# A change to a kernel

A Trainium2 kernel in raw Bass. Each change is traced through the code before it is run; then its result is given, and at the end why.

## The inputs

From the reference program:

~~~python
D_MODEL = 1024
BATCH = 1
SEQ = 512
DEPTH = 1
D_CONV = D_MODEL // 2
CONV_W = 3
D_RWKV = D_MODEL // 2
HEAD_SIZE = 64
N_HEADS = D_RWKV // HEAD_SIZE
DECAY_LORA = 64
ICLR_LORA = 64
GATE_LORA = 128
GN_EPS = 64e-5
D_FF = 2816
RMS_EPS = 1e-6
COLS_A = 3 * D_CONV
COLS_B = 3 * D_RWKV + DECAY_LORA + ICLR_LORA + GATE_LORA
COLS_G = 2 * D_MODEL
COLS_IN = COLS_A + COLS_B + COLS_G
SPLIT_B = [D_RWKV, 2 * D_RWKV, 3 * D_RWKV, 3 * D_RWKV + DECAY_LORA, 3 * D_RWKV + DECAY_LORA + ICLR_LORA]
_first_inputs = first_inputs
_narrow_inputs = first_inputs
DEPTH_2 = 2
GRID_W = 64
MIX_WIDTH = 2 * D_MODEL
FOURIER_WIDTH = MIX_WIDTH // 2
N_FOURIER_GROUPS = 4
FOURIER_GROUP = FOURIER_WIDTH // N_FOURIER_GROUPS
ATTN_WIDTH = MIX_WIDTH - FOURIER_WIDTH
HEAD_DIM = 128
N_Q_HEADS = ATTN_WIDTH // HEAD_DIM
N_KV_HEADS = 2
Q_PER_KV = N_Q_HEADS // N_KV_HEADS
KV_WIDTH = N_KV_HEADS * HEAD_DIM
Q_BLOCK = 128
ROPE_THETA = 10000.0
ROPE_AXIS_DIM = HEAD_DIM // 2
N_RNN_BLOCKS = 16
def setup_inputs(seed=0):
    out = dict(first_inputs(seed))
    for name, value in second_inputs(seed + 1).items():
        if name != "x":
            out[name + "_2"] = value
    return out
def setup_inputs(seed=0):
    import zlib
    import numpy as np
    out = dict(_drawn_inputs(seed))
    spreads = {}
    factors = {'even_norm_2': 8.0,
     'even_w_in_2': 5.885,
     'fourier_w_2': 5.977,
     'q_gain_2': 8.0,
     'k_gain_2': 8.0,
     'even_w_out_2': 5.898,
     'odd_norm_2': 64.0,
     'odd_w_in_2': 26.776,
     'conv_w_2': 27.6,
     'conv_b_2': 64.0,
     'gate_a_w_2': 64.0,
     'gate_a_b_2': 64.0,
     'gate_x_w_2': 60.144,
     'gate_x_b_2': 64.0,
     'rglru_lambda_2': 64.0,
     'odd_w_out_2': 26.592,
     'final_norm_2': 8.091}
    for name, (base, spread) in spreads.items():
        noise = np.random.default_rng([zlib.crc32(name.encode()), seed]).standard_normal(out[name].shape)
        drawn = base * np.exp(spread * noise) if base else spread * noise
        out[name] = __import__('jax').numpy.asarray(drawn.astype(out[name].dtype))
    for name, factor in factors.items():
        out[name] = (out[name] * factor).astype(out[name].dtype)
    return out
~~~

## The kernel

This version passes the check below. Parts that the changes do not touch are left out, as marked.

~~~python
from contextlib import ExitStack
import concourse.bass as bass
from concourse import mybir
ACT = mybir.ActivationFunctionType
ALU = mybir.AluOpType
AX_X = mybir.AxisListType.X
F32 = mybir.dt.float32
FR = mybir.dt.float32r
I32 = mybir.dt.int32
I8 = mybir.dt.int8
P = 128
T = 512
D = 1024
KD = D // P
KF = 2816 // P
BLK = 8
HEADS, HS = 8, 64
NJ = HEADS * HS // P
CH = 128
NCH = T // CH
EPS_RMS, EPS_GN = 1e-6, 64e-5
LEVELS = 7
QT = T // P
NRB = 16
INV_SQRT_E = 0.6065306597126334
COLS = {}
# ... lines 27 to 36 left out
NCOLS = _at
N_UP, N_DOWN = 2 * KF, KF
N_MIX, N_CONV, N_GATES, N_MERGE, N_WO = 14, 12, 16, 8, 8
K0, R0, V0 = 2, 6, 10
V_BANKS = (5, 6, 0, 1)
BONUS, ROOTS = (4, 5, 6, 3), (2, 3, 6, 7)
GATES = 4
N_PAIR, N_QK, N_HALF, N_RNN = 16, 10, 8, 32
NBLOCKS = 2 * (N_UP + N_DOWN) + N_MIX + N_CONV + N_GATES + N_MERGE + N_WO + N_PAIR + N_QK + 2 + 8 + 2 * N_HALF + N_RNN + 16
def col(par, name, i=0, n=1):
    return par[:, bass.ds(COLS[name] + i, n)]
def tile(buf, i):
    return buf[:, bass.ds(i, 1), :].rearrange("p a t -> p (a t)")
class Chain:
    def __init__(self, eng, sem):
        self.eng, self.sem, self.base, self.k, self.at = eng, sem, 0, 0, None
    def link(self, ins):
        ins.then_inc(self.sem, 1)
        self.k += 1
        self.eng.wait_ge(self.sem, self.base + self.k if self.at is None else self.at + (self.base + self.k))
    def enter(self, i, per):
        self.base, self.k, self.per, self.at = self.base + self.k, 0, per, i * per
    def leave(self, trips):
        assert self.k == self.per, (self.k, self.per)
        self.base, self.k, self.at = self.base + trips * self.per, 0, None
def program(nc, gate_store, xT, wstream, params, mats, masks, lora, gup, rope, dft_c, dft_s, fw, fw_mid, rgates, outT):
    with ExitStack() as ctx:
        def sb(name, shape, dt=F32, on=ctx):
            return on.enter_context(nc.sbuf_tensor(name, shape, dt))
        def sem(name):
            return ctx.enter_context(nc.semaphore(name))
        ps = ctx.enter_context(nc.psum_tensor("ps", [P, 8, T], F32))
# ... lines 69 to 72 left out
        par = sb("par", [P, NCOLS])
        mat = sb("mat", [P, 5, P])
        ones, bones, ident, perm, spread = (mat[:, k, :] for k in range(5))
        lev8 = sb("lev8", [P, LEVELS, 2, P], I8)
        tri8 = sb("tri8", [P, 4, P], I8)
        sq = sb("sq", [P, 2, T])
# ... lines 79 to 107 left out
            mix = sb("mix", [P, 14, T], F32, a)
            wd = sb("wd", [P, NJ, T], F32, a)
            kk = sb("kk", [P, NJ, T], F32, a)
# ... lines 111 to 116 left out
            dif = sb("dif", [P, 2, T], F32, a)
            kroot = sb("kroot", [P, NJ, T], F32, a)
        lora_s, gup_s = tok[:, 0, :], tok[:, 1, :]
# ... lines 120 to 169 left out
        v_chain = sem("vector_chain")
# ... lines 171 to 175 left out
        def x_at(k):
            return KD * (k - 1 if k < 5 else k)
        def h_at(k):
            return KD * (k if k < 3 else k - 1)
        ffn = [{q: sem(f"ffn{k}_{q}") for q in ("g", "u", "silu", "t", "hi", "hid")} for k in range(2)]
        mx_s = {q: sem(f"mixer_{q}") for q in (
            "small_loaded", "ya", "raw", "mix", "lora_in", "lora_mm", "lora_ev", "kk_sq", "kk_done", "kk_w", "gd", "gsig",
            "spilled_0", "spilled_1", "refilled_0", "refilled_1")}
# ... lines 184 to 227 left out
            def split(s):
                nc.gpsimd.tensor_scalar(w_hi[:, s, :], w_raw[:, s, :], 1.0, 0.0, ALU.mult, ALU.add).then_inc(w_hi_done, 1)
            def rest(s):
                nc.gpsimd.tensor_tensor(w_lo[:, s, :], w_raw[:, s, :], w_hi[:, s, :].bitcast(F32), ALU.subtract
                                        ).then_inc(w_split, 1)
# ... lines 233 to 246 left out
        def _(pe):
            mm = nc.tensor.matmul
            def mm3(out, s, k, hi, lo, start, stop, n=P):
                w = slice(k * n, (k + 1) * n)
                mm(out, w_hi[:, s, w], hi, start=start, stop=False)
                mm(out, w_hi[:, s, w], lo, start=False, stop=False)
                return mm(out, w_lo[:, s, w], hi, start=False, stop=stop)
            def dense(n, s, bank, hi, lo):
                pe.wait_ge(w_split, n + 1)
                for k in range(BLK):
                    last = mm3(ps[:, bank, :], s, k, hi[:, k, :], lo[:, k, :], k == 0, k == BLK - 1)
                last.then_inc(w_done, 1)
            def sum_squares(k):
                pe.wait_ge(nrm["acc"], (KD - 1) * (k + 1))
                mm(ps[:, 7, :], ones, root[:, 0, :], start=True, stop=True).then_inc(nrm["ss"], 1)
            def dense_third(n, sums):
                pe.wait_ge(w_split, n + 1)
                for k in range(BLK):
                    if k == BLK // 2:
                        sums()
                    last = mm3(ps[:, 2, :], 0, k, h_hi[:, k, :], h_lo[:, k, :], k == 0, k == BLK - 1)
                last.then_inc(w_done, 1)
            def dense_first(k, n):
                def high(s, m):
                    w = slice(m * P, (m + 1) * P)
                    mm(ps[:, s, :], w_hi[:, s, w], h_hi[:, m, :], start=(m == 0), stop=False)
                    mm(ps[:, s, :], w_lo[:, s, w], h_hi[:, m, :], start=False, stop=False)
                def low(s, m):
                    return mm(ps[:, s, :], w_hi[:, s, m * P:(m + 1) * P], h_lo[:, m, :], start=False, stop=(m == KD - 1))
# ... lines 276 to 288 left out
                last.then_inc(w_done, 1)
            def residual(name, nk, hi, lo, ready, base=0, free=(), between=None):
                def step(n, s, k, start, stop):
                    pe.wait_ge(ready, k + (base + 1))
                    pe.wait_ge(w_split, n + 1)
                    for m in range(KD):
                        last = mm3(ps[:, m, :], s, m, tile(hi, k), tile(lo, k), start, stop)
                        if stop and m < KD - 1:
                            last.then_inc(s_bank, 1)
                    last.then_inc(w_done, 1)
                f = first[name]
                if between is None:
                    for k in range(2):
                        step(f + k, k, k, k == 0, False)
                else:
                    for k in range(2):
                        pe.wait_ge(ready, k + (base + 1))
# ... lines 306 to 309 left out
                    for k in range(2):
# ... lines 311 to 313 left out
                        last.then_inc(w_done, 1)
                with pe.Fori(0, nk // 2 - 2) as i:
                    for s in range(2):
                        step(2 * i + (f + 2 + s), s, 2 * i + (2 + s), False, False)
                for k in range(nk - 2, nk):
                    step(f + k, k % 2, k, False, k == nk - 1)
            def ffn_up(k, name):
                q = ffn[k]
                f = first[name]
                dense_first(2 * k, f)
                dense_third(f + 2, lambda: sum_squares(2 * k))
                dense(f + 3, 1, 3, h_hi, h_lo)
                with pe.Fori(0, KF // 2 - 1) as i:
                    for s in range(4):
                        pe.wait_ge(q["u"] if s % 2 else q["g"], 2 * i + (s // 2 + 1))
                        dense(4 * i + (f + 4 + s), s % 2, s, h_hi, h_lo)
            pe.wait_ge(s_mat, 16)
            ffn_up(0, "up0")
            pe.wait_ge(ffn[0]["u"], KF)
            residual("down0", KF, hid_hi, hid_lo, ffn[0]["hid"])
            f = first["mix"]
            dense_first(1, f)
            dense_third(f + 2, lambda: sum_squares(1))
            dense(f + 3, 1, 3, h_hi, h_lo)
            for s in range(2):
                pe.wait_ge(mx_s["raw"], s + 1)
                dense(f + 4 + s, s, s, h_hi, h_lo)
            with pe.Fori(0, N_MIX // 2 - 3) as i:
                for s in range(2):
                    pe.wait_ge(mx_s["raw"], 2 * i + (s + 5))
                    dense(2 * i + (f + 6 + s), s, s, h_hi, h_lo)
            pe.wait_ge(mx_s["small_loaded"], 32)
            pe.wait_ge(mx_s["lora_in"], 3)
            pe.wait_ge(nrm["root"], 2)
            for n in range(4 * NJ):
                kind, j = n // NJ, n % NJ
                w = slice(j * P, (j + 1) * P)
                if kind == 2:
                    pe.wait_ge(mx_s["kk_sq"], j + 1)
                if n >= 6:
                    pe.wait_ge(mx_s["lora_ev"], n - 5)
                a, b = ((lora_s[0:64, w], sq[0:64, 0, :]), (lora_s[64:128, w], tmp[64:128, 0, :]),
                        (bones, dif[:, j % 2, :]), (gup_s[:, w], sq[:, 1, :]))[kind]
                mm(ps[:, 2 + n % 6, :], a, b, start=True, stop=True).then_inc(mx_s["lora_mm"], 1)
            f = first["conv"]
            pe.wait_ge(mx_s["raw"], N_MIX)
            for n in range(N_CONV):
                if n == 2:
                    pe.wait_ge(mx_s["lora_ev"], 4 * NJ)
                if n >= 6 and n % 3 == 0:
                    pe.wait_ge(mx_s["ya"], n // 3 - 1)
                dense(f + n, n % 2, n % 6, h_hi, h_lo)
            f = first["gates"]
            def dense_part(n, s, bank, half):
                if half == 0:
                    pe.wait_ge(w_split, n + 1)
                for k in range(4 * half, 4 * half + 4):
                    last = mm3(ps[:, bank, :], s, k, h_hi[:, k, :], h_lo[:, k, :], k == 0, k == BLK - 1)
                if half == 1:
                    last.then_inc(w_done, 1)
            def chunk(c):
                pe.wait_ge(rw["ops"], c + 1)
                pe.wait_ge(rw["vc"], c + 1)
                for q, src in enumerate((bc, kc_, root)):
                    for j in range(NJ):
                        w = slice(j * P, (j + 1) * P)
                        a = src[:, j, :] if q < 2 else root[:, 0, w]
                        last = nc.tensor.transpose(ps[:, q, w], a, ident)
                    last.then_inc(rw["tr"], 1)
                for h in range(HEADS):
                    j, p0 = h // 2, HS * (h % 2)
                    pp = slice(p0, p0 + HS)
                    bank = 4 + h % 4
                    if h >= 4:
                        pe.wait_ge(rw["sc"], HEADS * c + (h - 3))
                    mm(ps[:, bank, 0:256], bc[pp, j, :], ar[pp, j, :, :].rearrange("p a t -> p (a t)"), start=True, stop=True)
# ... lines 390 to 397 left out
                for l in range(LEVELS):
                    for g in range(2):
                        if l >= 1:
                            pe.wait_ge(rw["xx"], 4 * LEVELS * c + (4 * (l - 1) + 2 * g + 2))
                        for h in range(4 * g, 4 * g + 4):
                            last = mm(ps[:, g, (h % 4) * P:(h % 4 + 1) * P], scores[:, h, 0, :],
                                      xx[:, h, 0, :] if l else ident, start=True, stop=True)
                        last.then_inc(rw["t1mm"], 1)
                    if l == 0:
# ... lines 407 to 451 left out
                if type(c) is int:
                    pe.wait_ge(rw["y"], 2 * NCH)
                    for j in range(NJ):
                        mm(ps[:, j, :], bones, wd[:, j, :], start=True, stop=True).then_inc(po["mean"], 1)
                    pe.wait_ge(rw["s"], NCH + 1)
                    for j in range(NJ):
                        pe.wait_ge(po["rk"], j + 1)
                        if j == NJ - 1:
                            pe.wait_ge(po["yc"], NJ)
                        mm(ps[:, BONUS[j], :], bones, mix[:, K0 + j, :], start=True, stop=True).then_inc(po["bonus"], 1)
                    for j in range(NJ):
                        pe.wait_ge(po["sq"], j + 1)
# ... lines 464 to 473 left out
            def merge_a(n, s):
                pe.wait_ge(w_split, n + 1)
                for k in range(NJ):
                    mm3(ps[:, 4 * s, :], s, k, ya_hi[:, k, :], ya_lo[:, k, :], k == 0, k == NJ - 1)
            def merge_b(s, ready=None):
                for k in range(NJ):
                    if ready is not None:
                        pe.wait_ge(ready, k + 1)
                    last = mm3(ps[:, 4 * s + 1, :], s, NJ + k, yb_hi[:, k, :], yb_lo[:, k, :], k == 0, k == NJ - 1)
                last.then_inc(w_done, 1)
            def merge(n, s):
                merge_a(n, s)
                merge_b(s)
# ... lines 487 to 507 left out
            def pairs(name, ls, gs, behind_norm):
# ... lines 509 to 517 left out
                with pe.Fori(0, 3) as i:
                    for s in range(4):
                        pe.wait_ge(gs if s % 2 else ls, 2 * i + (s // 2 + 1))
                        dense(4 * i + (f + 4 + s), s % 2, s, h_hi, h_lo)
            pairs("pair0", ev["l0"], ev["g0"], True)
# ... lines 523 to 525 left out
            def channels(g):
                for t in range(QT):
                    if g >= 1:
                        pe.wait_ge(ev["chan"], QT * (g - 1) + t + 1)
                    for k in range(2):
                        last = mm(ps[:, t, 0:257], left[:, 2 * g + k, t * P:(t + 1) * P], dftc[:, k, :],
                                  start=(k == 0), stop=(k == 1))
                    last.then_inc(ev["chmm"], 1)
            def tokens(g):
                pe.wait_ge(ev["chan"], QT * (g + 1))
                if g >= 1:
                    pe.wait_ge(ev["fmix"], g)
                for part in range(2):
                    for t in range(QT):
                        last = mm(ps[:, 4, :], chan[:, t, P * part:P * part + P], dfts[:, part * QT + t, :],
                                  start=(part == 0 and t == 0), stop=(part == 1 and t == QT - 1))
                last.then_inc(ev["sqmm"], 1)
            def mixed(g):
                pe.wait_ge(ev["fmix"], g + 1)
                for e in range(2):
                    if g >= 1:
                        pe.wait_ge(ev["t"], 2 * g - 1 + e)
                    mm(ps[:, 6 + e, :], fws[:, (2 * g) * 2 + e, :], fmix[:, g, 0:T], start=True, stop=False)
                    mm(ps[:, 6 + e, :], fws[:, (2 * g + 1) * 2 + e, :], fmix[:, g, T:0:-1], start=False, stop=False)
                    mm(ps[:, 6 + e, :], fw128[0:4, 2 * g + e, :], ymid[0:4, :], start=False, stop=True
                       ).then_inc(ev["fwmm"], 1)
# ... lines 552 to 568 left out
            def project(n, s):
                if type(n) is not int or n >= 2:
                    pe.wait_ge(at["raw"], n - 1)
                dense(n + f, s, s, h_hi, h_lo)
            def sum_head(u):
                pe.wait_ge(at["sq"], u + 1)
                if type(u) is not int or u >= 1:
                    pe.wait_ge(at["root"], u)
                mm(ps[:, 2, :], ones, sq[:, 0, :], start=True, stop=True).then_inc(at["ssmm"], 1)
            def swap_halves(u, s):
                pe.wait_ge(at["qn"], u + 1)
                if type(u) is not int or u >= 1:
                    pe.wait_ge(at["qk"], u)
                mm(ps[:, 3, :], perm, qn[:, s, :], start=True, stop=True).then_inc(at["rot"], 1)
# ... lines 583 to 590 left out
            for t in range(QT):
                last = nc.tensor.transpose(ps[:, 4, t * P:(t + 1) * P], rinv[:, 0, t * P:(t + 1) * P], ident)
            last.then_inc(ev["col"], 1)
            f = first["v"]
            pe.wait_ge(at["raw"], 10)
# ... lines 596 to 609 left out
            def score(v, g):
                pe.wait_ge(at["qr"], v + 1)
                if type(v) is not int or v >= 1:
                    pe.wait_ge(at["exp"], QT * v)
                for t in range(QT):
                    mm(ps[:, 4 + t, :], qr[:, g, t * P:(t + 1) * P], left[:, g, :], start=True, stop=True).then_inc(at["smm"], 1)
            def head_gate(v, s, bank=3):
                if type(v) is not int or v >= 1:
                    pe.wait_ge(at["ag"], v)
                dense(v + first["ag"], s, bank, h_hi, h_lo)
            def turn(v, g):
                for t in range(QT):
                    pe.wait_ge(at["prob"], QT * v + (t + 1))
                    if type(v) is not int or QT * v + t >= 2:
                        pe.wait_ge(at["pt"], QT * v + (t - 1))
                    for k in range(QT):
                        last = nc.tensor.transpose(ps[:, t % 2, k * P:(k + 1) * P], prob[:, g, t, k * P:(k + 1) * P], ident)
                    last.then_inc(at["tr"], 1)
            def weigh(v, g):
                pe.wait_ge(at["pt"], QT * v + QT)
                if type(v) is not int or v >= 1:
                    pe.wait_ge(at["t"], v)
                for t in range(QT):
                    last = mm(ps[:, 2, :], vt[:, t, g * P:(g + 1) * P], probT[:, t, :], start=(t == 0), stop=(t == QT - 1))
                last.then_inc(at["pv"], 1)
            def head(v, g):
                score(v, g)
                head_gate(v, g)
                turn(v - 1, 1 - g)
                weigh(v - 1, 1 - g)
# ... lines 640 to 651 left out
            def last_head(k):
                if k == 0:
                    turn(7, 1)
                else:
                    weigh(7, 1)
                    pe.wait_ge(at["t"], HEADS)
            residual("eo1", KD, z_hi, z_lo, at["z"], free=(3, 4, 5, 6, 7), between=last_head)
            f = first["rnn"]
            def gates(b, s):
                pe.wait_ge(rg[f"w{s}"], 8 * b + (16 - 8 * s))
                pe.wait_ge(rg["xc"], b + 1)
                if type(b) is not int or b >= 1:
                    pe.wait_ge(rg["ri"], 4 * b)
                for k in range(4):
                    last = mm(ps[:, 4 + k, :], rg_w[:, s, k, :], xc[:, s, :], start=True, stop=True)
                last.then_inc(rg["gmm"], 1)
# ... lines 668 to 690 left out
            def last_gates(k):
                if k == 0:
                    gates(NRB - 1, 1)
                else:
                    pe.wait_ge(rg["ri"], 4 * NRB)
                    pe.wait_ge(rg["g"], NRB)
# ... lines 697 to 699 left out
        def _(act):
            A = nc.scalar.activation
            own = Chain(act, a_chain)
            def norm(k, where, g=None):
                def x_stands(m):
                    if k > 0:
                        act.wait_ge(nrm["x"], x_at(k) + m + 1)
                    elif m % 2 == 0:
                        act.wait_ge(s_x[m // 2], 16)
                        act.wait_ge(s_par, 16)
                if where == "h":
                    for m in range(KD):
                        x_stands(m)
                        A(h_hi[:, m, :], x[:, m, :], ACT.Copy, scale=col(par, g, m)).then_inc(nrm["hi"], 1)
                for m in range(KD):
                    if where != "h":
# ... lines 716 to 719 left out
                act.wait_ge(nrm["ss"], k + 1)
                A(root[:, 0, :], ps[:, 7, :], ACT.Sqrt, bias=col(par, "eps_rms"), scale=1.0 / D).then_inc(nrm["root"], 1)
            def two_norms():
                for m in range(KD):
                    act.wait_ge(nrm["x"], x_at(3) + m + 1)
                    A(h_hi[:, m, :], x[:, m, :], ACT.Copy, scale=gain2[:, m:m + 1]).then_inc(nrm["hi"], 1)
                for k in (3, 4):
                    for m in range(KD):
                        if k == 4 or m >= 2:
                            act.wait_ge(nrm["acc"], (KD - 1) * k + (max(1, m - 2) if m >= 2 else m - 1))
                        A(sq[:, m % 2, :], x[:, m, :], ACT.Square, scale=1.0 if k == 3 else col(par, "final_norm", m)
                          ).then_inc(nrm["sq"], 1)
                act.wait_ge(nrm["ss"], 4)
                A(tmp[:, 0, :], ps[:, 7, :], ACT.Sqrt, bias=col(par, "eps_rms"), scale=1.0 / D).then_inc(nrm["root"], 1)
                act.wait_ge(nrm["ss"], 5)
                A(root[:, 0, :], ps[:, 6, :], ACT.Sqrt, bias=eps2[:], scale=1.0 / D).then_inc(nrm["root"], 1)
            def ffn_up(k, name):
                q = ffn[k]
                with act.Fori(0, KF // 2) as i:
                    for s in range(2):
                        act.wait_ge(q["g"], 2 * i + (s + 1))
                        A(gate_s[:, s, :], gate_s[:, s, :], ACT.Silu).then_inc(q["silu"], 1)
                        act.wait_ge(q["t"], 2 * i + (s + 1))
                        act.sem_inc(s_act_pass, 1)
                        nc.scalar.copy(tile(hid_hi, 2 * i + s), hid_t[:, s, :]).then_inc(q["hi"], 1)
            act.wait_ge(rg["lexp"], 1)
            A(lam[:, 1, :], lam[:, 0, :], ACT.Exp, scale=-1.0).then_inc(rg["lexp"], 1)
            norm(0, "h", "ffn1_norm")
            ffn_up(0, "up0")
            act.wait_ge(w_done, first["mix"])
            act.dma_start(lora_s, lora).then_inc(mx_s["small_loaded"], 16)
            act.dma_start(gup_s, gup).then_inc(mx_s["small_loaded"], 16)
            norm(1, "h", "mix_norm")
            act.wait_ge(mx_s["mix"], 2)
            A(sq[0:64, 0, :], mix[0:64, 0, :], ACT.Tanh).then_inc(mx_s["lora_in"], 1)
            nc.scalar.copy(tmp[64:128, 0, :], mix[64:128, 0, :]).then_inc(mx_s["lora_in"], 1)
            A(sq[:, 1, :], mix[:, 1, :], ACT.Sigmoid).then_inc(mx_s["lora_in"], 1)
            for n in range(4 * NJ):
                kind, j = n // NJ, n % NJ
                act.wait_ge(mx_s["lora_mm"], n + 1)
                bank = ps[:, 2 + n % 6, :]
                if kind == 0:
                    A(wd[:, j, :], bank, ACT.Sigmoid, bias=col(par, "w0", j)).then_inc(mx_s["lora_ev"], 1)
                elif kind == 1:
                    A(bb[:, j, :], bank, ACT.Sigmoid, bias=col(par, "a0", j)).then_inc(mx_s["lora_ev"], 1)
                elif kind == 2:
                    A(kroot[:, j, :], bank, ACT.Sqrt).then_inc(mx_s["lora_ev"], 1)
                else:
                    nc.scalar.copy(gg[:, j, :], bank).then_inc(mx_s["lora_ev"], 1)
            act.wait_ge(mx_s["lora_ev"], NJ)
            for j in range(NJ):
                A(wd[:, j, :], wd[:, j, :], ACT.Exp, scale=-INV_SQRT_E).then_inc(mx_s["kk_w"], 1)
            def chunk_inputs(c):
                if type(c) is not int or c >= 1:
                    act.wait_ge(rw["umm"], c)
                nc.scalar.copy(root[:, 0, :].rearrange("p (j t) -> p j t", j=NJ),
                               mix[:, V0:V0 + NJ, bass.ds(c * CH, CH)]).then_inc(rw["vc"], 1)
                if type(c) is int and c == 0:
                    act.wait_ge(mx_s["ya"], NJ)
                for h in range(HEADS):
                    for z in range(2):
                        last = nc.scalar.copy(xx[:, h, z, :], ident)
                last.then_inc(rw["reset"], 1)
            def gate_tile(c, n):
                act.wait_ge(mx_s["gd"], GATES * c + (n + 1))
                A(mix[:, n % 2, :], mix[:, n % 2, :], ACT.Sigmoid).then_inc(mx_s["gsig"], 1)
                act.wait_ge(mx_s["gsig"], GATES * c + (n + 1))
                act.dma_start(gate_store[bass.ds(GATES * c + n, 1)].rearrange("a p t -> p (a t)"), mix[:, n % 2, :]
                              ).then_inc(mx_s[f"spilled_{n % 2}"], 16)
            def chunk(c, follows=True):
                for q in range(3):
                    act.wait_ge(rw["tr"], 3 * c + (q + 1))
                    nc.scalar.copy(tok[:, q, :], ps[:, q, :]).then_inc(rw["tok"], 1)
                for l in range(1, LEVELS):
                    for g in range(2):
                        act.wait_ge(rw["t1mm"], 2 * LEVELS * c + (2 * l + g + 1))
                        nc.scalar.copy(t1[:, 4 * g:4 * g + 4, :].rearrange("p h t -> p (h t)"), ps[:, g, :]).then_inc(rw["t1"], 1)
                    if l == 1:
                        gate_tile(c, 0)
                act.wait_ge(rw["rhsmm"], c + 1)
                rhs = sq[:, 0, :].rearrange("p (j e v) -> p e j v", j=NJ, e=2)
                for e in range(2):
                    last = nc.scalar.copy(rhs[:, e], ps[:, 2 + e, 0:256].rearrange("p (j v) -> p j v", j=NJ))
                last.then_inc(rw["rhs"], 1)
                act.wait_ge(rw["umm"], c + 1)
                nc.scalar.copy(sq[:, 1, :], ps[:, 0, :]).then_inc(rw["u"], 1)
                gate_tile(c, 1)
                if follows:
                    chunk_inputs(c + 1)
                gate_tile(c, 2)
                if not follows:
                    for j in range(NJ):
                        act.wait_ge(po["yc"], j + 1)
                        A(kk[:, j, :], wd[:, j, :], ACT.Square).then_inc(po["sq"], 1)
                    act.wait_ge(rw["s"], NCH + 1)
                    for s in range(2):
# ... lines 816 to 820 left out
                    act.wait_ge(po["var"], 1)
                    A(bb[:, 0, :], ps[:, 0, :], ACT.Sqrt, bias=col(par, "eps_gn"), scale=1.0 / HS).then_inc(po["root"], 1)
                gate_tile(c, 3)
            chunk_inputs(0)
            with act.Fori(0, NCH - 1) as c:
                chunk(c)
            chunk(NCH - 1, follows=False)
# ... lines 828 to 832 left out
            def merge(m, s, more):
                act.wait_ge(po["mg_t"], m + 1)
                act.sem_inc(s_act_pass, 1)
                nc.scalar.copy(tile(mg_hi, m), mt[:, s, 1, :]).then_inc(po["mg_hi"], 1)
                if more:
                    act.dma_start(sga[:, s], gate_store[bass.ds(2 * m + 4, 2)].rearrange("a p t -> p a t")
                                  ).then_inc(mx_s[f"refilled_{s}"], 16)
            with act.Fori(0, KD // 2 - 1) as i:
                for s in range(2):
                    merge(2 * i + s, s, True)
# ... lines 843 to 852 left out
            def pairs(gs, rs):
                with act.Fori(0, 4) as i:
                    for s in range(2):
                        act.wait_ge(gs, 2 * i + (s + 1))
                        act.sem_inc(s_act_pass, 1)
                        A(tile(right, 2 * i + s), tile(right, 2 * i + s), ACT.Silu).then_inc(rs, 1)
# ... lines 859 to 872 left out
            def square_head(u):
                if type(u) is not int or u >= 1:
                    act.wait_ge(at["ssmm"], u)
                act.wait_ge(at["raw"], u + 1)
                act.sem_inc(s_act_pass, 1)
                A(sq[:, 0, :], tile(left, u), ACT.Square).then_inc(at["sq"], 1)
            def root_head(u):
                act.wait_ge(at["ssmm"], u + 1)
                if type(u) is not int or u >= 1:
                    act.wait_ge(at["qn"], u)
                A(root[:, 0, :], ps[:, 2, :], ACT.Sqrt, bias=col(par, "eps_rms"), scale=1.0 / P).then_inc(at["root"], 1)
            square_head(0)
            with act.Fori(0, 9) as i:
# ... lines 886 to 888 left out
            def copy_turned(v):
                if type(v) is not int or v >= 1:
                    act.wait_ge(at["pv"], v)
                for t in range(QT):
                    act.wait_ge(at["tr"], QT * v + (t + 1))
                    nc.scalar.copy(probT[:, :, t * P:(t + 1) * P], ps[:, t % 2, :].rearrange("p (k t) -> p k t", k=QT)
                                   ).then_inc(at["pt"], 1)
            def z_part(v):
                act.wait_ge(at["t"], v + 1)
                act.sem_inc(s_act_pass, 1)
                nc.scalar.copy(tile(z_hi, v), tmp[:, 1, :]).then_inc(at["hi"], 1)
            def exps(v, g):
                if type(v) is not int or v >= 2:
                    act.wait_ge(at["tr"], QT * v - QT)
                for t in range(QT):
                    act.wait_ge(at["max"], QT * v + (t + 1))
                    A(prob[:, g, t, :], ps[:, 4 + t, :], ACT.Exp, bias=mx[:, 16 * g + t:16 * g + t + 1], scale=P ** -0.5,
                      accum_out=mx[:, 16 * g + 4 + t:16 * g + 5 + t]).then_inc(at["exp"], 1)
            def silu(v, g):
                act.wait_ge(at["ag"], v + 1)
                A(right[:, g, :], right[:, g, :], ACT.Silu).then_inc(at["silu"], 1)
            def head(v, g):
                exps(v, g)
                copy_turned(v - 1)
                z_part(v - 1)
                silu(v, g)
# ... lines 915 to 926 left out
            def block_gates(b, s, acquire):
                act.wait_ge(rg["gmm"], b + 1)
                if acquire:
                    act.wait_ge(rg["y"], b - 1)
                for k in range(4):
                    name, d = ("gate_a_b_2", "gate_x_b_2")[k % 2], k // 2
                    A(ri[:, s, k, :], ps[:, 4 + k, :], ACT.Sigmoid, bias=col(par, name, b + 16 * d)).then_inc(rg["ri"], 1)
                act.dma_start(rg_w[:, s], rgates[bass.ds(b + 2, 1)].rearrange("a p k q -> p (a k) q")
                              ).then_inc(rg[f"w{s}"], 16)
# ... lines 936 to 953 left out
            def pair_values(b):
                for s in range(2):
                    act.wait_ge(rg["t"], b + (s + 1))
                    act.sem_inc(s_act_pass, 1)
                    nc.scalar.copy(tile(y_hi, b + s), th[:, s, 1, :]).then_inc(rg["hi"], 1)
# ... lines 959 to 971 left out
        def _(dve):
            V = nc.vector
            own = Chain(dve, v_chain)
            def norm(k, where, g):
                if where == "h":
                    for m in range(KD):
                        dve.wait_ge(nrm["hi"], h_at(k) + m + 1)
                        rest_of_h(m, g)
                sum_up(k)
                if where != "h":
                    done = s_out_t if where == "out" else nrm["x"]
                    for m in range(KD):
                        V.scalar_tensor_tensor(out=x[:, m, :], in0=x[:, m, :], scalar=col(par, g, m),
                                               in1=rinv[:, 0, :], op0=ALU.mult, op1=ALU.mult).then_inc(done, 1)
            def rest_of_h(m, g):
                V.scalar_tensor_tensor(out=h_lo[:, m, :], in0=x[:, m, :],
                                       scalar=gain2[:, m:m + 1] if g == "gain2" else col(par, g, m),
                                       in1=h_hi[:, m, :].bitcast(F32), op0=ALU.mult, op1=ALU.subtract
                                       ).then_inc(nrm["h"], 1)
            def sum_up(k):
                sum_tiles(k)
                dve.wait_ge(nrm["root"], k + 1)
                own.link(V.reciprocal(rinv[:, 0, :], root[:, 0, :]))
            def sum_tiles(k):
                for m in range(1, KD):
                    dve.wait_ge(nrm["sq"], KD * k + m + 1)
                    if m >= 2:
                        dve.wait_ge(nrm["acc"], (KD - 1) * k + m - 1)
                    V.tensor_tensor(root[:, 0, :], sq[:, 0, :] if m == 1 else root[:, 0, :], sq[:, m % 2, :], ALU.add
                                    ).then_inc(nrm["acc"], 1)
            def sum_both():
                sum_tiles(3)
                dve.wait_ge(nrm["acc"], (KD - 1) * 4)
                dve.wait_ge(nrm["sq"], KD * 4 + 1)
                own.link(V.scalar_tensor_tensor(out=tmp[:, 1, :], in0=root[:, 0, :], scalar=EPS_RMS, in1=sq[:, 0, :],
                                                op0=ALU.mult, op1=ALU.add))
                for m in range(1, KD):
                    dve.wait_ge(nrm["sq"], KD * 4 + m + 1)
                    dve.wait_ge(nrm["acc"], (KD - 1) * 4 + m - 1)
                    V.tensor_tensor(tmp[:, 1, :], tmp[:, 1, :], sq[:, m % 2, :], ALU.add).then_inc(nrm["acc"], 1)
                dve.wait_ge(nrm["root"], 5)
                own.link(V.reciprocal(rinv[:, 0, :], root[:, 0, :]))
            def finish_norm_3():
                dve.wait_ge(nrm["root"], 4)
                own.link(V.reciprocal(tmp[:, 0, :], tmp[:, 0, :]))
                for m in range(KD):
                    V.scalar_tensor_tensor(out=x[:, m, :], in0=x[:, m, :], scalar=col(par, "final_norm", m),
                                           in1=tmp[:, 0, :], op0=ALU.mult, op1=ALU.mult).then_inc(nrm["x"], 1)
                dve.wait_ge(nrm["x"], x_at(4) + KD)
            def divided(out, bank):
                return V.tensor_tensor(out, ps[:, bank, :], rinv[:, 0, :], ALU.mult)
            def ffn_up(k, name):
                q, f = ffn[k], first[name]
                with dve.Fori(0, KF // 2) as i:
                    own.enter(i, 0)
                    for s in range(2):
# ... lines 1028 to 1038 left out
                        dve.wait_ge(q["hid"], m + 1)
                    own.leave(0)
            BANKS = {1: 0, 2: 1, 3: 2, 5: 3, 6: 4, 7: 5}
            def add_to_x(k, until, scale, g=None):
                for m in range(KD):
                    if m < KD - 1:
                        dve.wait_ge(s_bank, (KD - 1) * BANKS[k] + m + 1)
                    else:
                        dve.wait_ge(w_done, until)
                    V.scalar_tensor_tensor(out=x[:, m, :], in0=ps[:, m, :], scalar=scale, in1=x[:, m, :],
                                           op0=ALU.mult, op1=ALU.add).then_inc(nrm["x"], 1)
                if g is not None:
                    for m in range(KD):
                        n = {3: 4, 6: 5}.get(k, k)
# ... lines 1053 to 1055 left out
            lm = par[:, COLS["rglru_lambda_2"]:COLS["rglru_lambda_2"] + 32]
            own.link(V.tensor_scalar(lam[:, 0, :], lm, -1.0, None, ALU.mult))
            own.link(V.tensor_tensor(lam[:, 0, :], lam[:, 0, :], lm, ALU.max))
            dve.sem_inc(rg["lexp"], 1)
            dve.wait_ge(rg["lexp"], 2)
            own.link(V.tensor_scalar(lam[:, 2, :], lam[:, 1, :], 2.0, None, ALU.add))
            own.link(V.reciprocal(lam[:, 2, :], lam[:, 2, :]))
            own.link(V.tensor_tensor(lam[:, 2, :], lam[:, 2, :], lam[:, 1, :], ALU.mult))
            own.link(V.tensor_tensor(lam[:, 3, :], lam[:, 2, :], lam[:, 2, :], ALU.mult))
            own.link(V.tensor_scalar(lam[:, 4, :], lam[:, 3, :], 1.0 / 17, 1.0 / 15, ALU.mult, ALU.add))
            for k in (13, 11, 9, 7, 5, 3, 1):
                own.link(V.tensor_tensor(lam[:, 4, :], lam[:, 4, :], lam[:, 3, :], ALU.mult))
                own.link(V.tensor_scalar(lam[:, 4, :], lam[:, 4, :], 1.0 / k, None, ALU.add))
            own.link(V.tensor_tensor(lam[:, 4, :], lam[:, 4, :], lam[:, 2, :], ALU.mult))
            own.link(V.tensor_scalar(lam[:, 5, :], lm, -1.0, 0.0, ALU.mult, ALU.max))
            own.link(V.scalar_tensor_tensor(out=lam[:, 5, :], in0=lam[:, 4, :], scalar=2.0, in1=lam[:, 5, :],
                                            op0=ALU.mult, op1=ALU.add))
            own.link(V.tensor_scalar(lam[:, 5, :], lam[:, 5, :], 8.0, None, ALU.mult))
            for q in range(4):
                dve.wait_ge(s_x[q], 16)
            norm(0, "h", "ffn1_norm")
            V.tensor_tensor(gain2[:], col(par, "final_norm", 0, KD), col(par, "even_norm_2", 0, KD), ALU.mult)
            own.link(V.tensor_tensor(eps2[:], col(par, "eps_rms"), col(par, "eps_rms"), ALU.mult))
            dve.wait_ge(s_masks, 16)
            V.tensor_copy(lev8[:].rearrange("p a b c -> p (a b c)"), m32[:, 0:LEVELS * 2 * P])
            own.link(V.tensor_copy(tri8[:].rearrange("p a b -> p (a b)"), m32[:, LEVELS * 2 * P:]))
            ffn_up(0, "up0")
            add_to_x(1, first["mix"], 0.5, "mix_norm")
            sum_up(1)
            own.link(V.memset(padc[:, :, 0:2], 0.0))
            own.link(V.memset(padm[:, :, 0:1], 0.0))
            f = first["mix"]
            def shifted(m, s, bank):
                dve.wait_ge(w_done, m + (f + 1))
                divided(padm[:, s, 1:T + 1], bank).then_inc(mx_s["raw"], 1)
                dve.wait_ge(mx_s["raw"], m + 1)
                own.link(V.tensor_tensor(dif[:, s, :], padm[:, s, 0:T], padm[:, s, 1:T + 1], ALU.subtract))
                own.link(V.scalar_tensor_tensor(out=tile(mix, m), in0=dif[:, s, :],
                                                scalar=col(par, "mu_b", m), in1=padm[:, s, 1:T + 1],
                                                op0=ALU.mult, op1=ALU.add))
                dve.sem_inc(mx_s["mix"], 1)
            for m in range(4):
                shifted(m, m % 2, m)
            with dve.Fori(0, N_MIX // 2 - 2) as i:
                own.enter(i, 4)
                for s in range(2):
                    shifted(2 * i + (4 + s), s, s)
            own.leave(N_MIX // 2 - 2)
            for j in range(NJ):
                s = j % 2
                own.link(V.tensor_scalar(kk[:, j, :], mix[:, K0 + j, :], col(par, "k_k", j), None, ALU.mult))
                if j >= 2:
                    dve.wait_ge(mx_s["lora_mm"], 2 * NJ + j - 1)
                V.tensor_tensor(dif[:, s, :], kk[:, j, :], kk[:, j, :], ALU.mult).then_inc(mx_s["kk_sq"], 1)
            for j in range(NJ):
                s = j % 2
                dve.wait_ge(mx_s["lora_ev"], NJ + j + 1)
                own.link(V.tensor_scalar(csb[:, s, :], bb[:, j, :], 1.0, col(par, "k_a", j), ALU.subtract, ALU.mult))
                own.link(V.scalar_tensor_tensor(out=mix[:, K0 + j, :], in0=csb[:, s, :], scalar=1.0,
                                                in1=mix[:, K0 + j, :], op0=ALU.add, op1=ALU.mult))
            for j in range(NJ):
                s = j % 2
                dve.wait_ge(mx_s["lora_ev"], 2 * NJ + j + 1)
                own.link(V.tensor_scalar(csb[:, s, :], kroot[:, j, :], 1e-12, None, ALU.max))
                own.link(V.reciprocal(csb[:, s, :], csb[:, s, :]))
                own.link(V.tensor_tensor(kk[:, j, :], kk[:, j, :], csb[:, s, :], ALU.mult))
                own.link(V.scalar_tensor_tensor(out=bb[:, j, :], in0=kk[:, j, :], scalar=-1.0, in1=bb[:, j, :],
                                                op0=ALU.mult, op1=ALU.mult))
            dve.wait_ge(mx_s["kk_w"], NJ)
            dve.wait_ge(mx_s["lora_mm"], 4 * NJ)
            own.link(V.memset(st[:], 0.0))
            own.link(V.memset(pe_[:], 1.0))
            dve.sem_inc(rw["s"], 1)
            def decays(c):
                tt = bass.ds(c * CH, CH)
                for j in range(NJ):
                    own.link(V.tensor_tensor_scan(pe_[:, j, 1:CH + 1], wd[:, j, tt], wd[:, j, tt], 1.0, ALU.mult, ALU.bypass))
                own.link(V.reciprocal(rmid[:], pe_[:, :, 64:65]))
                own.link(V.tensor_tensor(pn[:], pe_[:], rmid[:].broadcast_to([P, NJ, CH + 1]), ALU.mult))
                pinv = tmp[:, 0, :].rearrange("p (j t) -> p j t", j=NJ)
                own.link(V.reciprocal(pinv, pn[:, :, 1:CH + 1]))
                own.link(V.tensor_tensor(bc[:], bb[:, :, tt], pinv, ALU.mult))
                own.link(V.tensor_tensor(kc_[:], mix[:, K0:K0 + NJ, tt], pinv, ALU.mult))
            def operands(c):
                tt = bass.ds(c * CH, CH)
                own.link(V.tensor_tensor(st0[:], st[:], pe_[:, :, 64:65].broadcast_to([P, NJ, HS]), ALU.mult))
                own.link(V.tensor_tensor(ar[:, :, 0, :], kk[:, :, tt], pn[:, :, 0:CH], ALU.mult))
                V.tensor_tensor(ar[:, :, 1, :], mix[:, R0:R0 + NJ, tt], pn[:, :, 1:CH + 1], ALU.mult).then_inc(rw["ops"], 1)
            def gate_tile(c, n, bank):
                if type(c) is not int or c >= 1 or n >= 2:
                    dve.wait_ge(mx_s[f"spilled_{n % 2}"], 32 * c + 16 * (n // 2))
                dve.wait_ge(w_done, GATES * c + (first["gates"] + n + 1))
                divided(mix[:, n % 2, :], bank).then_inc(mx_s["gd"], 1)
            def chunk(c, follows=True):
                tt = bass.ds(c * CH, CH)
# ... lines 1151 to 1166 left out
                for l in range(1, LEVELS):
                    for hp in range(4):
                        dve.wait_ge(rw["xmm"], 4 * (LEVELS - 1) * c + (4 * l + hp - 3))
                        dve.sem_inc(s_pass, 1)
                        z = slice(0 if l < LEVELS - 1 else 1, 2)
                        n = z.stop - z.start
                        m = lev8[:, l, z].rearrange("p a t -> p (a t)").rearrange("p (b t) -> p b t", b=1)
# ... lines 1174 to 1177 left out
                gate_tile(c, 1, 1)
                own.link(V.tensor_scalar(pend[:], pn[:, :, CH:CH + 1], 1.0, None, ALU.mult))
                if follows:
                    decays(c + 1)
                dve.wait_ge(rw["ysmm"], c + 1)
                for e in range(2):
                    pp = slice(64 * e, 64 * e + 64)
                    V.tensor_scalar(wd[pp, :, tt], ps[pp, 4 + e, :].rearrange("p (j t) -> p j t", j=NJ), 1.0, None, ALU.mult
                                    ).then_inc(rw["y"], 1)
                own.link(V.tensor_tensor(st0[:], st0[:], ps[:, 6, 0:256].rearrange("p (j v) -> p j v", j=NJ), ALU.add))
# ... lines 1188 to 1191 left out
                else:
                    for j in range(NJ):
                        V.scalar_tensor_tensor(out=mix[:, K0 + j, :], in0=mix[:, R0 + j, :], scalar=col(par, "r_k", j),
                                               in1=mix[:, K0 + j, :], op0=ALU.mult, op1=ALU.mult).then_inc(po["rk"], 1)
                gate_tile(c, 2, 7)
                if not follows:
# ... lines 1198 to 1245 left out
            for j in range(NJ + 1):
                if j < NJ:
                    dve.wait_ge(po["bc"], j + 1)
                    own.link(V.tensor_tensor(wd[:, j, :], wd[:, j, :], ps[:, ROOTS[j], :], ALU.mult))
                    V.tensor_tensor(wd[:, j, :], wd[:, j, :], mix[:, V0 + j, :], ALU.add).then_inc(po["t"], 1)
                if j >= 1:
                    dve.wait_ge(po["hi"], j)
# ... lines 1253 to 1273 left out
            def pairs(name, ls, gs):
                f = first[name]
                with dve.Fori(0, 4) as i:
                    for s in range(2):
                        dve.wait_ge(w_done, 4 * i + (f + 2 * s + 1))
                        divided(tile(left, 2 * i + s), 2 * s).then_inc(ls, 1)
                        dve.wait_ge(w_done, 4 * i + (f + 2 * s + 2))
                        divided(tile(right, 2 * i + s), 2 * s + 1).then_inc(gs, 1)
# ... lines 1282 to 1302 left out
            def raw_head(n, s):
                dve.wait_ge(w_done, n + (f + 1))
                divided(tile(left, n), s).then_inc(at["raw"], 1)
            def scale_head(u, s, gain):
                dve.wait_ge(at["root"], u + 1)
                own.link(V.reciprocal(sq[:, 1, :], root[:, 0, :]))
                V.scalar_tensor_tensor(out=qn[:, s, :], in0=tile(left, u), scalar=gain, in1=sq[:, 1, :],
                                       op0=ALU.mult, op1=ALU.mult).then_inc(at["qn"], 1)
            def rotate(u, s):
                dve.wait_ge(at["rot"], u + 1)
                own.link(V.tensor_tensor(tmp[:, 0, :], ps[:, 3, :], rope_s[:, 1, :], ALU.mult))
                own.link(V.tensor_tensor(qn[:, s, :], qn[:, s, :], rope_s[:, 0, :], ALU.mult))
                V.tensor_tensor(tile(left, u), qn[:, s, :], tmp[:, 0, :], ALU.add).then_inc(at["qk"], 1)
                dve.wait_ge(at["qk"], u + 1)
# ... lines 1317 to 1335 left out
            rotate(8, 0)
            dve.wait_ge(ev["col"], 1)
            own.link(V.tensor_copy(mx[:, 32:36], ps[:, 4, ::P]))
            dve.wait_ge(w_done, first["v"] + 2)
            for t, bank in enumerate(V_BANKS):
                V.tensor_scalar(vt[:, t, :], ps[:, bank, 0:256], mx[:, 32 + t:33 + t], None, ALU.mult).then_inc(ev["v"], 1)
            def fix_head(v, g):
                if type(v) is not int or v >= 2:
                    dve.wait_ge(at["smm"], QT * v - QT)
                V.tensor_scalar(qr[:, g, :], tile(left, v + 2), 1.0, None, ALU.mult).then_inc(at["qr"], 1)
            def soften(v, g, follows=True):
                o = 16 * g
# ... lines 1348 to 1359 left out
            def gate(v, g, bank=3):
                dve.wait_ge(w_done, v + (first["ag"] + 1))
                divided(right[:, g, :], bank).then_inc(at["ag"], 1)
            def z_part(v, g):
                dve.wait_ge(at["pv"], v + 1)
                dve.wait_ge(at["silu"], v + 1)
                V.tensor_tensor(tmp[:, 1, :], ps[:, 2, :], right[:, g, :], ALU.mult).then_inc(at["t"], 1)
                dve.wait_ge(at["hi"], v + 1)
                V.tensor_tensor(tile(z_lo, v), tmp[:, 1, :], tile(z_hi, v).bitcast(F32), ALU.subtract
                                ).then_inc(at["z"], 1)
                dve.wait_ge(at["z"], v + 1)
            def head(v, g, follows=True):
                soften(v, g, follows)
                gate(v, g)
                z_part(v - 1, 1 - g)
# ... lines 1375 to 1404 left out
            def gate(n, b, s):
                dve.wait_ge(w_done, n + (s + 3))
                divided(sgate[:, s, :], 2 + s).then_inc(rg["g"], 1)
            def rates(b, s):
                dve.wait_ge(rg["ri"], 4 * b + 4)
                for d in range(2):
                    V.tensor_scalar(ri[:, s, 2 * d, :], ri[:, s, 2 * d, :], lam[:, 5, bass.ds(b + 16 * d, 1)], None, ALU.mult
                                    ).then_inc(rg["nla"], 1)
                    own.link(V.tensor_tensor(ri[:, s, 2 * d + 1, :], ri[:, s, 2 * d + 1, :], xc[:, s, :], ALU.mult))
# ... lines 1414 to 1434 left out
            def rests(b):
                for s in range(2):
                    dve.wait_ge(rg["hi"], b + (s + 1))
                    V.tensor_tensor(tile(y_lo, b + s), th[:, s, 1, :], tile(y_hi, b + s).bitcast(F32), ALU.subtract
                                    ).then_inc(rg["z"], 1)
# ... lines 1440 to 1459 left out
MIX_ORDER = [12, 13, 4, 5, 6, 7, 0, 1, 2, 3, 8, 9, 10, 11]
def weight_stream(w):
    import numpy as np
    def by_output(m, cols):
        k = m.shape[0] // 128
        return m[:, cols].reshape(k, 128, -1, 128).transpose(2, 1, 0, 3)
    def by_input(m):
        return m.reshape(m.shape[0] // 128, 128, 8, 128)
    def turns(*parts):
        return np.stack(parts, 1).reshape(-1, 128, 8, 128)
# ... lines 1470 to 1502 left out
    bones = np.kron(np.eye(2), np.ones((64, 64)))
# ... lines 1504 to 1525 left out
    sq = 2 * np.pi * np.outer(np.arange(512), np.arange(512)) / 512
# ... lines 1527 to 1531 left out
def kernel(**inputs):
# ... lines 1533 to 1536 left out
    par = np.zeros((NCOLS, 128), np.float32)
# ... lines 1538 to 1572 left out
    for name, a in arrays.items():
        feed[name] = np.ascontiguousarray(a)
        aps.append(nc.dram_tensor(name, a.shape, mb.dt.from_np(a.dtype), kind="ExternalInput").ap())
    aps.append(nc.dram_tensor("outT", (128, 8, 512), mb.dt.float32, kind="ExternalOutput").ap())
    gate_store = nc.dram_tensor("gate_store", (N_GATES, 128, 512), mb.dt.float32, kind="Internal").ap()
# ... lines 1578 to 1581 left out
~~~

## The check

Each version is built for the chip and then run in the instruction-level simulator with its race detector on. The run must end, and the outputs must be finite and agree with the reference within bounds. A version can fail by a data race, a semaphore race, a deadlock, NaN or inf, wrong values, a read of memory that it has not written, or a refusal by the build. The simulator fills memory that was never written with NaN and refuses most reads of bytes that still belong to an earlier tile.

## Change 1, to the kernel above

~~~diff
--- before.py
+++ after.py
@@ -353,7 +353,7 @@
                 if n >= 6:
                     pe.wait_ge(mx_s["lora_ev"], n - 5)
                 a, b = ((lora_s[0:64, w], sq[0:64, 0, :]), (lora_s[64:128, w], tmp[64:128, 0, :]),
-                        (bones, dif[:, j % 2, :]), (gup_s[:, w], sq[:, 1, :]))[kind]
+                        (bones, kroot[:, j, :]), (gup_s[:, w], sq[:, 1, :]))[kind]
                 mm(ps[:, 2 + n % 6, :], a, b, start=True, stop=True).then_inc(mx_s["lora_mm"], 1)
             f = first["conv"]
             pe.wait_ge(mx_s["raw"], N_MIX)
@@ -1094,19 +1094,19 @@
                                                 scalar=col(par, "mu_b", m), in1=padm[:, s, 1:T + 1],
                                                 op0=ALU.mult, op1=ALU.add))
                 dve.sem_inc(mx_s["mix"], 1)
-            for m in range(4):
-                shifted(m, m % 2, m)
-            with dve.Fori(0, N_MIX // 2 - 2) as i:
+            def kk_squares(j):
+                own.link(V.tensor_scalar(kk[:, j, :], mix[:, K0 + j, :], col(par, "k_k", j), None, ALU.mult))
+                V.tensor_tensor(kroot[:, j, :], kk[:, j, :], kk[:, j, :], ALU.mult).then_inc(mx_s["kk_sq"], 1)
+            for m in range(6):
+                shifted(m, m % 2, m if m < 4 else m % 2)
+                if m in (3, 5):
+                    for j in range(m - 3, m - 1):
+                        kk_squares(j)
+            with dve.Fori(0, N_MIX // 2 - 3) as i:
                 own.enter(i, 4)
                 for s in range(2):
-                    shifted(2 * i + (4 + s), s, s)
-            own.leave(N_MIX // 2 - 2)
-            for j in range(NJ):
-                s = j % 2
-                own.link(V.tensor_scalar(kk[:, j, :], mix[:, K0 + j, :], col(par, "k_k", j), None, ALU.mult))
-                if j >= 2:
-                    dve.wait_ge(mx_s["lora_mm"], 2 * NJ + j - 1)
-                V.tensor_tensor(dif[:, s, :], kk[:, j, :], kk[:, j, :], ALU.mult).then_inc(mx_s["kk_sq"], 1)
+                    shifted(2 * i + (6 + s), s, s)
+            own.leave(N_MIX // 2 - 3)
             for j in range(NJ):
                 s = j % 2
                 dve.wait_ge(mx_s["lora_ev"], NJ + j + 1)
~~~

### Trace

1. The diff, hunk by hunk.
 - PE, kind 2 of the lora loop: the moving operand becomes `kroot[:, j, :]` instead of `dif[:, j % 2, :]`; bank `2 + n % 6` and semaphores `kk_sq`, `lora_mm` stay.
 - DVE, new `kk_squares(j)`: reads `mix[:, K0 + j, :]`, writes `kk[:, j, :]` (linked) and `kroot[:, j, :]`, increments `kk_sq`.
 - DVE, the unrolled head becomes six `shifted` calls with bank `m if m < 4 else m % 2`, and `kk_squares` for j = m-3, m-2 after m = 3 and m = 5.
 - DVE, the Fori becomes `N_MIX // 2 - 3` trips with `shifted(2 * i + (6 + s), s, s)`, and `leave` gets the same count.
 - DVE, the old loop over NJ goes, and with it the wait `mx_s["lora_mm"] >= 2 * NJ + j - 1` for j >= 2.

2. Tile coverage. N_MIX is 14. Head: m = 0..5. Fori trips: 7 - 3 = 4, giving m = 6,7; 8,9; 10,11; 12,13. All fourteen tiles appear once. `w_done` waits are `m + (f + 1)`, so f+5 for m=4, f+7 for m=6, f+14 for m=13: the same values as before for each m.

3. Do the banks still match PE? PE uses `dense_third` into bank 2, `dense(f + 3, 1, 3, ...)` into bank 3, then `dense(f + 4 + s, s, s, ...)` into banks 0 and 1, then the Fori `dense(2 * i + (f + 6 + s), s, s, ...)`. DVE reads m=4 from 4 % 2 = 0, m=5 from 1, m=6 from 0, m=7 from 1. These agree. `dense_first` is partly left out, but m=0 and m=1 keep banks 0 and 1 as before.

4. Reuse of banks by PE: `pe.wait_ge(mx_s["raw"], s + 1)` precedes tiles 4 and 5, and `2 * i + (s + 5)` precedes tile 6+2i+s. Tile 6 waits for raw 5, that is, bank 0 read for m=4; tile 7 waits for raw 6; tile 13 (i=3, s=1) waits for 12, the reading of m=11. DVE still increments `raw` once per tile in order. The added squares sit between m=3 and m=4 and only delay DVE; neither instruction waits on anything from PE, so no cycle comes in.

5. Chain counts. `own.enter(i, 4)`: each `shifted` has two links (subtract, scalar_tensor_tensor), two calls per trip make 4, so `assert self.k == self.per` holds. `leave(4)` advances base by 4 x 4 = 16, the number of increments made by four trips. The links inside `kk_squares` run outside the Fori, where `at` is None, so each waits for base + k; with two squares after m=3 the count has gone up by 8 from shifted and 2 more from kk. `enter` folds k into base. The counts agree.

6. Are the mix tiles written before the squares? K0 = 2. After m=3, range(0, 2) gives j = 0, 1, reading mix tiles 2 and 3. After m=5, range(2, 4) gives j = 2, 3, reading tiles 4 and 5. `shifted(m)` ends with a linked write of `tile(mix, m)`, so DVE has waited for tile 3 before reading it, and for tile 5 likewise. The square reads `kk[:, j, :]` after the link on its writer. The same-engine read-after-write, which the Trainium skill says needs a semaphore on VectorE, has one here.

7. Who writes kroot before the PE read? `V.tensor_tensor(kroot[:, j, :], ...)` writes all 128 x 512 elements of tile j, then increments `kk_sq`. PE waits `kk_sq >= j + 1`. VectorE is strict FIFO and each later increment comes after the earlier; with j = 0, 1, 2, 3 in program order the value j+1 means square j is done. No other instruction in print increments `kk_sq`.

8. Does ACT overwrite kroot while PE reads it? ACT does `act.wait_ge(mx_s["lora_mm"], n + 1)` and then `A(kroot[:, j, :], bank, ACT.Sqrt)` with n = 8 + j. lora_mm reaches 9 when the matmul for j=0 is complete, and that is the only reader of tile 0. For j=3 the value is 12. PE matmuls complete in order, and the increment is attached to the matmul itself. The earlier DVE write to the same tile is ordered through kk_sq, PE and lora_mm. Tiles of other j are disjoint.

9. DVE reading kroot: `dve.wait_ge(mx_s["lora_ev"], 2 * NJ + j + 1)` precedes `V.tensor_scalar(csb[:, s, :], kroot[:, j, :], 1e-12, ...)`; lora_ev 9+j is the Sqrt on tile j. So the root, not the square, is read.

10. The removed lora_mm wait. It guarded reuse of `dif[:, s, :]` against PE's reading. PE no longer reads dif; only DVE uses dif, with links. The next DVE actions, csb and mix K0+j, wait for `lora_ev >= NJ + j + 1`, and `memset(st)` still follows `lora_mm >= 4 * NJ`. The later `kk` overwrite for tile j follows lora_ev 9+j, which follows square j. Nothing else leaned on the removed wait.

11. Rewriting of mix K0+j in the k_a stage: the linked tensor_scalar read of it finished long before. ACT's printed reads here are mix tiles 0 and 1, untouched by the squares.

12. Earlier first write of kk and kroot: could their bytes still belong to a previous phase? `kk` comes from the same context `a` as `mix`, `kroot` from another context that is also named `a`. What occupied that space before is partly left out. Before the first `shifted`, DVE has gone through `add_to_x(1, first["mix"], ...)`, which waits `w_done >= first["mix"]`, so the down0 matmuls have ended and with them the hid reads. `mix`, of `kk`'s context, is first written at that point too, and the squares follow four tiles later.

13. Legality: `bones` is fp32 and kroot is F32 [128, 512] in SBUF, as dif was; output is one 512-column bank. DVE inputs of the square are one tile from partition 0, no quadrant difference. No new allocation is made. PE's bank use `2 + n % 6` is unchanged, and by then DVE has left banks 2 and 3: the lora loop follows `lora_in`, and the last raw banks are 0 and 1. The values computed are the same squares.

14. Weighing: no fault stands. The riskiest new access is kroot holding first the squares and then the roots; `act.wait_ge(mx_s["lora_mm"], n + 1)` closes it. The second is the early write of `kk` and `kroot`, closed as far as printed by the `w_done` wait in `add_to_x`. The forecast is that the version passes.

Verdict before the run: it passes the check (chance of passing: 93 in 100).

### Result

The version failed with a data race.

~~~text
RaceCondition: Single-core race (core 0)
READ(mix) without proper synchronization with prior op WRITE(mix) which is DVE instruction #203, but this READ is only synchronized with DVE instructions through #201.
Prior Instruction I-6143 : DVE TensorScalarPtr out=[dt.float32@mix_set:R[DVE_tmp_6141][[7168, 128], [1, 512]]] in=[dt.float32@dif_set+512:[[1024, 128], [1, 512]], dt.float32@par_set:R[DVE_tmp_6148][[290, 128], [1, 1]], dt.float32@padm_set+514:[[1026, 128], [1, 512]]] op0=AluOpType.mult reverse0=False op1=AluOpType.add reverse1=False apply_transpose=False is_tensor_scalar_addr=False is_scalar_tensor_tensor=True is_tensor_tensor_scan=False negate_second_output=False  update:S[vector_chain]++1
Current Instruction I-4845 : ACT TensorCopy out=[dt.float32@root_set:[[512, 128], [1, 512]]] in=[dt.float32@mix_set+5120:[[7168, 128], [512, 4], [1, 128]]]  update:S[rwkv_vc]++1
~~~

## Trying a fix

The message sets ACT's copy (I-4845) from `mix_set+5120`, that is `V0 = 10` times 512, tiles 10 to 13, against a `shifted` write (I-6143), DVE #203; ACT is ordered only through #201. In `chunk_inputs(0)` nothing waits for these tiles. Before the change all squares followed tile 13, so `kk_sq`, PE's kind 2 matmul and `lora_mm` carried the order to ACT. Moving `kk_squares` to m = 3 and 5 cut that path. PE's last `raw` wait before the lora loop is 12, the division of m = 11, not its mix write; tiles 12 and 13 are uncovered too. ACT needs `mx_s["mix"] >= N_MIX`: each increment follows the linked mix write. Waiting at the copy keeps the early squares.

~~~diff
--- before.py
+++ after.py
@@ -822,4 +822,5 @@
                     A(bb[:, 0, :], ps[:, 0, :], ACT.Sqrt, bias=col(par, "eps_gn"), scale=1.0 / HS).then_inc(po["root"], 1)
                 gate_tile(c, 3)
+            act.wait_ge(mx_s["mix"], N_MIX)
             chunk_inputs(0)
             with act.Fori(0, NCH - 1) as c:
~~~

Six head calls and four trips of two raise `mix` to 14, each time after the linked write, so ACT's copy follows tiles 10 to 13. No cycle arises: `shifted` waits for PE's `w_done`, and those dense blocks precede the lora loop and need nothing from this ACT point. The remaining risk is another access, perhaps in left-out lines, that leaned on the late `kk_sq`; the printed later reads of mix come through `ops` or later semaphores, so a pass is likely. Chance of passing: 89 in 100.

The patched version passed the check.

The run confirms the cause: with the wait for all fourteen `mix` increments the race is gone, and no second fault shows; the patched version was not run on a chip. The patch cures the fault. It gives up no part of the change: the squares stay early, and ACT's first copy starts only once tiles 10 to 13, which it reads, are written. The printed lines show no other place to mend.

## Why change 1 failed

The copy in `chunk_inputs(0)` has no wait of its own: for c = 0 the `rw["umm"]` wait is skipped, and the `mx_s["ya"]` wait comes after the copy.

The Trainium skill's architecture page says that engines are ordered only by semaphores and that unsynced access to the same memory is a real hazard, so a chip could read stale V values.

The trace in hindsight. Step 11 went wrong: "ACT's printed reads here are mix tiles 0 and 1, untouched by the squares." The printed `chunk_inputs(0)` follows the `kk_w` loop on ACT and reads the V tiles as well.

Step 10 listed what the removed `lora_mm` wait guarded, but the lost order lay in the moved `kk_sq` increments. Step 7 took `kk_sq` to mean only that square j is done, without asking what else its old position after the Fori told other engines. Listing ACT's waits from `mix >= 2` up to `chunk_inputs(0)` would have shown it: then come `lora_mm` and `lora_ev`, none now behind the mix writes of m = 11, 12 and 13.

Step 14's "no fault stands" falls with these. Step 13 is right that DVE has left banks 2 and 3, but not because of `lora_in`: that stands behind `mix >= 2`, tiles 0 and 1 only, and it is PE's own `raw` wait, up to 12, that covers m = 2 and 3. Step 4 places the added squares only between m = 3 and m = 4; the pair for j = 2 and 3 stands between m = 5 and the Fori, which alters no count. The counts in steps 2 to 5 and the kroot ordering in steps 8 and 9 hold on recount, and the patched version leaves them as they are.

To carry over. When a change moves a semaphore increment earlier on its queue, list every read and write that it used to follow and no longer does, and check each conflicting access that was ordered after them only through that increment.
